# A change to a kernel

A Trainium2 kernel in raw Bass. Each change is traced through the code before it is run; then its result is given, and at the end why.

## The inputs

From the reference program:

~~~python
D_MODEL = 1024
BATCH = 1
SEQ = 512
DEPTH = 1
DEC_BATCH = 8
DEC_SEQ = 8
PAST_LEN = 4096
PAGE_SIZE = 128
HG_HEADS = 8
HG_DK = D_MODEL // HG_HEADS
HG_DV = HG_DK
HG_WIDTH = HG_HEADS * HG_DK
HG_CHUNK = 32
NSA_HEADS = 16
NSA_HD = D_MODEL // NSA_HEADS
NSA_KV_HEADS = 4
NSA_GROUP = NSA_HEADS // NSA_KV_HEADS
NSA_WIDTH = NSA_HEADS * NSA_HD
KV_WIDTH = NSA_KV_HEADS * NSA_HD
N_NSA_BRANCH = 3
CMP_BLOCK = 32
SEL_BLOCK = 64
SEL_TOPK = 8
WINDOW = 512
Q_BLOCK = 128
SEL_Q_BLOCK = 64
FORCE_BONUS = 1.0e4
ATT_SCALE = NSA_HD ** -0.5
N_BRANCH = 2
D_FF = 2816
CONV_W = 3
EPS = 1e-6
NEG = -1e30
IN_SPLITS = (HG_WIDTH,) * 4 + (NSA_WIDTH,) + (KV_WIDTH,) * 6 + (NSA_HEADS * N_NSA_BRANCH, N_BRANCH * D_MODEL)
IN_COLS = sum(IN_SPLITS)
IN_OFFSETS = [int(o) for o in np.cumsum(IN_SPLITS)[:-1]]
kernel_name = 'hybrid_hgrn2_nsa_convffn_step'
_drawn_inputs = setup_inputs
def setup_inputs(seed: int = 0) -> dict:
    key = jax.random.key(seed)
    ks = jax.random.split(key, 24)
    f32 = jnp.float32
    n_pages = PAST_LEN // PAGE_SIZE
    n_used = DEC_BATCH * n_pages
    n_pool = (5 * n_used + 3) // 4
    wb = min(WINDOW, PAST_LEN)
    nrm = lambda k, shape, s: jax.random.normal(k, shape, f32) * s
    page_table = jax.random.permutation(ks[0], n_pool)[:n_used].reshape(DEC_BATCH, n_pages).astype(jnp.int32)
    return {
        'x_prompt': nrm(ks[1], (BATCH, SEQ, D_MODEL), 1.0),
        'x_sample': nrm(ks[2], (DEC_BATCH, DEC_SEQ, D_MODEL), 1.0),
        'cache_cmp_kv': nrm(ks[3], (DEPTH, n_pool, PAGE_SIZE, 2, NSA_KV_HEADS, NSA_HD), 1.0),
        'cache_sel_kv': nrm(ks[4], (DEPTH, n_pool, PAGE_SIZE, 2, NSA_KV_HEADS, NSA_HD), 1.0),
        'page_table': page_table,
        'state_win_kv': nrm(ks[5], (DEPTH, DEC_BATCH, wb, 2, NSA_KV_HEADS, NSA_HD), 1.0),
        'state_hgrn': nrm(ks[6], (DEPTH, DEC_BATCH, HG_HEADS, HG_DK, HG_DV), 0.5),
        'state_conv': nrm(ks[7], (DEPTH, DEC_BATCH, CONV_W - 1, 2 * D_FF), 1.0),
        'w_in': nrm(ks[8], (DEPTH, D_MODEL, IN_COLS), D_MODEL ** -0.5),
        'hg_lb_logits': nrm(ks[9], (DEPTH + 1, HG_WIDTH), 0.1),
        'hg_norm_g': 1.0 + nrm(ks[10], (DEPTH, HG_DV), 0.05),
        'w_out': nrm(ks[11], (DEPTH, D_MODEL, D_MODEL), D_MODEL ** -0.5),
        'w_up': nrm(ks[12], (DEPTH, D_MODEL, 2 * D_FF), D_MODEL ** -0.5),
        'conv_w': nrm(ks[13], (DEPTH, CONV_W, 2 * D_FF), 0.5),
        'conv_b': nrm(ks[14], (DEPTH, 2 * D_FF), 0.01),
        'w_down': nrm(ks[15], (DEPTH, D_FF, D_MODEL), D_FF ** -0.5),
        'g_pre_mix': 1.0 + nrm(ks[16], (DEPTH, D_MODEL), 0.05),
        'g_post_mix': 1.0 + nrm(ks[17], (DEPTH, D_MODEL), 0.05),
        'g_pre_ffn': 1.0 + nrm(ks[18], (DEPTH, D_MODEL), 0.05),
        'g_post_ffn': 1.0 + nrm(ks[19], (DEPTH, D_MODEL), 0.05),
    }
def setup_inputs(seed=0):
    import zlib
    import numpy as np
    out = dict(_drawn_inputs(seed))
    spreads = {}
    factors = {'conv_b': 6.082}
    for name, (base, spread) in spreads.items():
        noise = np.random.default_rng([zlib.crc32(name.encode()), seed]).standard_normal(out[name].shape)
        drawn = base * np.exp(spread * noise) if base else spread * noise
        out[name] = __import__('jax').numpy.asarray(drawn.astype(out[name].dtype))
    for name, factor in factors.items():
        out[name] = (out[name] * factor).astype(out[name].dtype)
    return out
~~~

## The kernel

This version passes the check below. Parts that the changes do not touch are left out, as marked.

~~~python
import numpy as np
import concourse.bass as bass
from concourse import mybir
from contextlib import ExitStack
F32 = mybir.dt.float32
BF16 = mybir.dt.bfloat16
U32 = mybir.dt.uint32
I32 = mybir.dt.int32
ALU = mybir.AluOpType
ACT = mybir.ActivationFunctionType
AX = mybir.AxisListType
P = 128
D = 1024
T = 512
SB = 8
ST = 8
S = SB * ST
N = T + S
NHF = N // 2
KD = D // P
PT = T // P
TT = PT + 1
# ... lines 23 to 27 left out
NH, G, R, HD = 16, 4, 4, 64
KV = G * HD
BR = 3
CB = 32
PB = T // CB
NPG = 32
SELB = 64
NSB = NPG * P // SELB
WIN = 512
FF = 2816
NF = FF // P
EPS = 1e-6
NEG = -1.0e30
BONUS = 1.0e4
SCALE = HD ** -0.5
WB = 256
O_HQ, O_HF, O_HI, O_HG, O_NQ, O_KV = 0, D, 2 * D, 3 * D, 4 * D, 5 * D
O_NG = O_KV + 6 * KV
O_MG = O_NG + NH * BR
C_KS, C_VS, C_KW, C_VW = 2 * KV, 3 * KV, 4 * KV, 5 * KV
NSLOT = 4
U_KV = 4 * HH
U_KT = U_KV + 18
U_CM = U_KT + 4
U_NQ = U_CM + 1
U_NG = U_NQ + 8
U_MG = U_NG + 1
U_UP = U_MG + 16
B_KV = 4 * HH
B_NQ = B_KV + 6
B_NG = B_NQ + 4
B_MG = B_NG + 1
B_WO = B_MG + 8
B_UP = B_WO + 4
B_DN = B_UP + NF
DN_T = [(0, 4), (4, 4), (8, 4), (12, 4), (16, 4), (20, 2)]
PGC = 4
# ... lines 65 to 71 stand in the diff
def build(nc, x_p, x_s, cache_c, cache_s, ptab, win_kv, st_hg, st_cv, w_in, lb_lg, hg_g, w_out, w_up,
          conv_w, conv_b, w_down, g_pm, g_qm, g_pf, g_qf,
          y_p, y_s, cmp_p, cmp_s, sel_p, sel_s, win_p, win_s, hgo_p, hgo_s, cv_p, cv_s):
    ctx = ExitStack()
    with ctx:
        def sb(name, shape, dt=F32):
            return ctx.enter_context(nc.sbuf_tensor(name, shape, dt))
        def sem(name):
            return ctx.enter_context(nc.semaphore(name))
        ident = sb("ident", [P, P])
        identb = sb("identb", [P, P], BF16)
        ones = sb("ones", [P, P])
        zerob = sb("zerob", [P, P], BF16)
        swap = sb("swap", [P, P])
        penf = sb("penf", [P, P])
        penb = sb("penb", [P, P], BF16)
        hmask = sb("hmask", [P, P])
        hmask_s = sb("hmask_s", [S, S])
        scanm = sb("scanm", [P, N])
        cmask = sb("cmask", [P, CPT])
        cmask_s = sb("cmask_s", [S, SB])
        amean = sb("amean", [P, CPT])
        avm = sb("avm", [P, PT, R, CB])
        cm01 = sb("cm01", [P, PT, PB])
        cpen = sb("cpen", [P, PT, PB])
        rmat = sb("rmat", [P, G * ST])
        rmatT = sb("rmatT", [G * ST, P])
        rep8 = sb("rep8", [ST, P])
        c16 = sb("c16", [ST, 2, ST])
        pen8 = sb("pen8", [P, 2, ST])
        pnew = sb("pnew", [P, SB, S])
        epsc = sb("epsc", [P, 1])
        prow = sb("prow", [33, P])
        par = sb("par", [P, 33])
        cpar = sb("cpar", [P, 4, 2 * NF])
# ... lines 107 to 128 left out
        def view(n, start=None):
            a = at[0] if start is None else start
            at[0] = a + n
            assert at[0] <= M, (at[0], M)
            return mem[:, a:a + n]
# ... lines 134 to 136 left out
        wring = view(NSLOT * KD * WB)
        wslot = [wring[:, s * KD * WB:(s + 1) * KD * WB] for s in range(NSLOT)]
        cmt = view(SB * 2 * KV).rearrange("p (b c) -> p b c", c=2 * KV)
        a_kvt = at[0]
        kvt = view(TT * 6 * KV).rearrange("p (i c) -> p i c", c=6 * KV)
        a_r = at[0]
        CROW = 4 * 2 * KV
        cring = [view(CROW, a_kvt + i * CROW) for i in range(3)]
        cpart = view(2 * KV)
        at[0] = a_r
        qb, gb, eb, rb, fb, xb = [[view(N) for _ in range(2)] for _ in range(6)]
        vt = [view(TT * P).rearrange("p (i c) -> p i c", c=P) for _ in range(2)]
        vm = [view(CPT * P).rearrange("p (c v) -> p c v", v=P) for _ in range(2)]
        vms = view(SB * P).rearrange("p (b v) -> p b v", v=P)
        att = view(T).rearrange("p (i t) -> p i t", t=P)
        att_s = view(S)
        ktok = view(T).rearrange("p (i t) -> p i t", t=P)
        ktok_s = view(P)
        dec = [view(NCH + SB) for _ in range(2)]
        st = view((NCH + 1) * P).rearrange("p (c v) -> p c v", v=P)
        s0s = [view(SB * P).rearrange("p (b v) -> p b v", v=P) for _ in range(2)]
        s1s = view(SB * P).rearrange("p (b v) -> p b v", v=P)
        at[0] = a_r
        xt = [view(D) for _ in range(2)]
        xn = [view(D) for _ in range(2)]
        junk = view(D)
        crow = view(4 * P).rearrange("p (a c) -> p a c", c=P)
        at[0] = a_r
        onsa = view(KD * N).rearrange("p (k n) -> p k n", n=N)
        kT = view(4 * N).rearrange("p (b g n) -> p b g n", b=2, g=2)
        kcz = view(4 * PB).rearrange("p (g e c) -> p g e c", g=2, e=2)
        qbd = view(SB * 2 * S).rearrange("p (b g q) -> p b g q", b=SB, g=2)
        a_vcz = at[0]
        vcz = view(G * R * HD).rearrange("p (g r d) -> p g r d", g=G, r=R)
        a_d = at[0]
        nqT = view(KD * N).rearrange("p (k n) -> p k n", n=N)
        pr = [view(T) for _ in range(4)]
        pT = [view(T).rearrange("p (j t) -> p j t", t=P) for _ in range(4)]
        pcw = view(NH * PB).rearrange("p (h c) -> p h c", c=PB)
        pcm = view(NH * CB).rearrange("p (h c) -> p h c", c=CB)
        pcT = [view(T).rearrange("p (g t) -> p g t", t=P) for _ in range(2)]
        at[0] = a_d
# ... lines 179 to 189 stand in the diff
        pTs.append(view(PGC * P).rearrange("p (j q) -> p j q", q=P))
        assert at[0] <= a_kvt + PT * 6 * KV
        at[0] = a_vcz
        psm, psg, pscT = view(P), view(P), [view(P) for _ in range(2)]
        pair, imp, imr, pen32 = view(NSB), view(NSB + 1), view(NSB + 1), view(NSB + 1)
        penq = [view(NSB + 1) for _ in range(2)]
        assert at[0] <= a_d
        a_x1 = a_kvt - SB * 2 * KV
        at[0] = a_x1
        x1 = view(TT * D).rearrange("p (i c) -> p i c", c=D)
        gqm, gqf = view(D), view(D)
        a_f = at[0]
        xr = [view(D) for _ in range(2)]
        hn = [view(D) for _ in range(2)]
        assert at[0] <= a_r
        at[0] = a_r + KD * N
        mgb = [view(N) for _ in range(2)]
        junk2 = view(D)
        at[0] = a_f
        gT = view(NF * N).rearrange("p (j n) -> p j n", n=N)
        EXS = 2 + T
        EXT = EXS + SB * (ST + 2)
        ext = [[view(EXT) for _ in range(2)] for _ in range(2)]
        CVW = EXT - 2
        cva = [[view(EXT) for _ in range(2)] for _ in range(2)]
        sge = [view(EXT) for _ in range(2)]
        cog = [view(2 * (2 + 2 * SB)) for _ in range(2)]
        NCO = 2 + 2 * SB
        cvx = view(2 * FF)
        cvi, cvo = cvx[0:2 * SB, :], cvx[32:32 + NCO, :]
        fo = view(TT * 512, a_ohg).rearrange("p (i c) -> p i c", c=512)
        junk3 = view(D)
        ftmp = view(512)
        ps = ctx.enter_context(nc.psum_tensor("ps", [P, 8, 512], F32))
        par_in = sem("par_in")
# ... lines 225 to 234 left out
        w_in_s = [sem(f"w_in{i}") for i in range(NSLOT)]
# ... lines 236 to 292 left out
        pg_k = [sem(f"pg_k{i}") for i in range(NKR)]
        pg_v = [sem(f"pg_v{i}") for i in range(NVR)]
# ... lines 295 to 303 left out
        epT_ok = sem("epT_ok")
        epv_ok = sem("epv_ok")
        eo_ok = sem("eo_ok")
# ... lines 307 to 315 left out
        c10_ok = sem("c10_ok")
        pq_ok = sem("pq_ok")
# ... lines 318 to 350 left out
        def wcols(b):
            s = wslot[b % NSLOT]
# ... lines 353 to 359 left out
            if b < B_NG:
                gp, rp = divmod(b - B_NQ, 2)
# ... lines 362 to 378 left out
            h, q = divmod(b - B_DN, len(DN_T))
# ... lines 380 to 383 left out
        landed, n_in = [], [0] * NSLOT
        for b in range(B_ALL):
            n_in[b % NSLOT] += 16 * len(wcols(b))
            landed.append(n_in[b % NSLOT])
# ... lines 388 to 391 left out
        def block_used(b):
# ... lines 393 to 406 left out
            h, q = divmod(b - B_DN, len(DN_T))
# ... lines 408 to 411 left out
        UNITS = [(i, h, br) for i in range(PT) for h in range(NH) for br in range(2)]
# ... lines 413 to 416 left out
        kland, kcount = [], [0] * NKR
        for kq in range(SB * (NPC + 1)):
            kcount[kq % NKR] += 16 * (PGC if kq % (NPC + 1) < NPC else 1)
            kland.append(kcount[kq % NKR])
        vland, vcount = [], [0] * NVR
        for kq in range(SB * (NPC + 1)):
            vcount[kq % NVR] += 16 * (PGC if kq % (NPC + 1) < NPC else 1)
            vland.append(vcount[kq % NVR])
# ... lines 425 to 430 left out
        def _(sp):
            for k, a in enumerate((g_pm, g_pf)):
                sp.dma_start(prow[8 * k:8 * k + 8, :], a.rearrange("l (k p) -> (l k) p", p=P)).then_inc(par_in, 16)
            sp.dma_start(prow[16:32, :], lb_lg.rearrange("l (k p) -> (l k) p", p=P)).then_inc(par_in, 16)
            sp.dma_start(prow[32:33, :], hg_g).then_inc(par_in, 16)
            sp.dma_start(crow[0:2 * NF, 0:3, :], conv_w.rearrange("l w (c p) -> (l c) w p", p=P)).then_inc(par_in, 16)
            sp.dma_start(crow[0:2 * NF, 3, :], conv_b.rearrange("l (c p) -> (l c) p", p=P)).then_inc(par_in, 16)
            sp.dma_start(ptb[:, :], ptab.rearrange("(o b) j -> o (b j)", o=1)).then_inc(pt_in, 16)
            for i in range(TT):
                wait(sp, xn_ok, i - 1)
                sp.dma_start(xt[i % 2][0:TR[i], :], xrows(i)).then_inc(x_in[i % 2], 16)
            def weights(b):
                if b >= NSLOT:
                    sp.wait_ge(*block_used(b - NSLOT))
                for dst, src in wcols(b):
                    sp.dma_start(dst, src).then_inc(w_in_s[b % NSLOT], 16)
            for b in range(B_MG):
                weights(b)
            sp.wait_ge(gate_ok, 1)
            sp.dma_start(gate_d, gate[0:S, PT, :]).then_inc(gate_out, 16)
            sp.wait_ge(gate_out, 16)
            for h in range(NH):
                sp.dma_start(gateq[h * ST:(h + 1) * ST, :, :],
                             gate_d.rearrange("(b t) c -> t b c", t=ST)[:, :, h * BR:(h + 1) * BR]).then_inc(gq_in, 16)
            sp.wait_ge(pt_in, 80)
            sp.wait_ge(proj, U_NG + 1)
            sp.wait_ge(pv_ok, NU)
            sp.wait_ge(qbd_ok, 1)
            def page(b, j):
                return sp.value_load(ptb[0:1, b * NPG + j:b * NPG + j + 1], min_val=0, max_val=cache_s.shape[1] - 1)
            def loads(kq, ring, sems, what):
                b, c = divmod(kq, NPC + 1)
                slot = kq % len(ring)
                if c < NPC:
                    for j in range(PGC):
                        p = page(b, c * PGC + j)
                        sp.dma_start(ring[slot][:, j, :], pages[bass.ds(p, 1), :, what, :].rearrange("n r c -> (n r) c")).then_inc(sems[slot], 16)
# ... lines 468 to 474 stand in the diff
                    loads(kq, kring, pg_k, 0)
                m = kq - VD
                if m >= 0:
                    if m >= NVR:
                        bb, cc = divmod(m - NVR, NPC + 1)
                        sp.wait_ge(epv_ok, NC * bb + cc + 1)
                    loads(m, vring, pg_v, 1)
            sp.wait_ge(epv_ok, NC * SB)
            sp.wait_ge(eo_ok, SB)
            sp.wait_ge(ons_ok, 1)
            sp.dma_start(gqm, g_qm.to_broadcast([P, D])).then_inc(par_in, 16)
            sp.dma_start(gqf, g_qf.to_broadcast([P, D])).then_inc(par_in, 16)
            sp.dma_start(cvi, st_cv.rearrange("l b w c -> (l b w) c")).then_inc(cvi_in, 16)
            for b in range(B_MG, B_UP):
                weights(b)
            for i in range(TT):
                wait(sp, x1_ok, i - 1)
                sp.dma_start(xr[i % 2][0:TR[i], :], xrows(i)).then_inc(xr_in[i % 2], 16)
            for b in range(B_UP, B_ALL):
                weights(b)
            sp.wait_ge(cvo_ok, NF)
            sp.dma_start(cv_p.rearrange("l b w c -> (l b w) c"), cvo[0:2, :]).then_inc(y_out, 16)
            sp.dma_start(cv_s.rearrange("l b w c -> (l b w) c"), cvo[2:NCO, :]).then_inc(y_out, 16)
            for i in range(TT):
                sp.wait_ge(y_ok, i + 1)
                dst = y_p.rearrange("b t c -> (b t) c")[i * P:(i + 1) * P, :] if i < PT else y_s.rearrange("b t c -> (b t) c")
                sp.dma_start(dst, x1[0:TR[i], i, :]).then_inc(y_out, 16)
            sp.wait_ge(y_out, 16 * (TT + 2))
            sp.wait_ge(kvo_out, 16 * (5 + SB))
            sp.wait_ge(hgo_out, 32 * HH)
            sp.wait_ge(win_out, 16 * SB)
        @block.gpsimd
        def _(pool):
            g = nc.gpsimd
# ... lines 509 to 512 left out
            for v, x in ((ident, 0.0), (ones, 1.0), (penf, 0.0), (hmask, 1.0), (hmask_s, 1.0), (scanm, 1.0),
                         (cmask, 1.0), (cmask_s, 1.0), (cm01, 1.0), (c16, 0.0), (epsc, EPS), (pnew, NEG), (zerob, 0.0)):
# ... lines 515 to 539 left out
            def gather(n):
                for _ in range(n):
# ... lines 542 to 544 left out
                    wait(pool, cg_used, k - 2)
                    b, q = divmod(k, 8)
# ... lines 547 to 550 left out
            for h in range(HH + 1):
                if h < HH:
                    wait(pool, ohg_ok, h - 1)
                    pool.dma_start(s0s[h % 2], st_hg[0, :, h, :, :].rearrange("b k v -> k b v")).then_inc(s0_in[h % 2], 16)
                if h > 0:
# ... lines 556 to 558 left out
                    for i in range(PT):
                        wait(pool, u_ok, 6 * (o - 1) + i + 3 if i < 2 else 6 * o + i - 1)
                        g.tensor_tensor(vm[i % 2], vo[:, i, :].unsqueeze(1).to_broadcast([P, CPT, P]),
                                        cmask[:, :].unsqueeze(2).to_broadcast([P, CPT, P]), ALU.mult).then_inc(vm_ok, 1)
                    wait(pool, u_ok, 6 * o)
# ... lines 564 to 575 left out
            for n, (i, h, br) in enumerate(UNITS):
# ... lines 577 to 586 left out
            for j in range(NF):
                pool.wait_ge(ext_ok, j + 1)
                wait(pool, cot_ok, j - 1)
# ... lines 590 to 596 left out
        def _(act):
# ... lines 598 to 619 left out
            def h_ef(h):
                u = 4 * h
                unit(u)
                wait(act, ohg_ok, h - 1)
# ... lines 624 to 658 left out
            def kv_rows(u):
                b, k = divmod(u - U_KV, 3)
                unit(u)
                c0 = b * KV
                if k < 2:
                    ins = a.activation(kvt[:, 2 * k:2 * k + 2, c0:c0 + KV], ps[:, 2 * (u % 2):2 * (u % 2) + 2, 0:KV], ACT.Copy)
                else:
                    ins = a.activation(kvt[0:S, PT, c0:c0 + KV], ps[0:S, 2 * (u % 2), 0:KV], ACT.Copy)
# ... lines 667 to 697 left out
            for k, (op, os) in enumerate(((cmp_p, cmp_s), (sel_p, sel_s), (win_p, None))):
                c0 = 2 * KV * k
                act.dma_start(op[0, 0].rearrange("(i p) h g d -> p i (h g d)", p=P), kvt[:, 0:PT, c0:c0 + 2 * KV]).then_inc(kvo_out, 16)
                if os is not None:
                    act.dma_start(os[0].rearrange("b t h g d -> (b t) (h g d)"), kvt[0:S, PT, c0:c0 + 2 * KV]).then_inc(kvo_out, 16)
            for b in range(SB):
                act.dma_start(win_s[0, b, WIN - ST:WIN].rearrange("w h g d -> w (h g d)"),
                              kvt[b * ST:(b + 1) * ST, PT, C_KW:C_KW + 2 * KV]).then_inc(kvo_out, 16)
            act.wait_ge(ohg_ok, HH)
            act.wait_ge(hgo_out, 32 * HH)
            for u in range(U_KT, U_CM):
                br, gp = divmod(u - U_KT, 2)
                unit(u)
                a.activation(kT[:, br, gp, 0:T], ps[:, 2 * (u % 2), :], ACT.Copy)
                a.activation(kT[:, br, gp, T:N], ps[:, 2 * (u % 2) + 1, 0:S], ACT.Copy).then_inc(kT_ok, 1)
# ... lines 713 to 728 left out
            for n in range(NU + TLAG):
                if n < NU:
                    i, h, br = UNITS[n]
                    w = (i + 1) * P
                    act.wait_ge(nm_ok, n + 1)
                    wait(act, t_ok, n - 3)
# ... lines 735 to 737 left out
                if m >= 0:
                    i, h, br = UNITS[m]
# ... lines 740 to 742 left out
                    wait(act, pv_ok, m - 3)
# ... lines 744 to 753 left out
            def e_c7(b):
                act.wait_ge(c7_ok, b + 1)
                if b >= 2:
                    act.wait_ge(epv_ok, NC * (b - 2) + 1)
                a.activation(pscT[b % 2], cbank(b)[:, 384:512], ACT.Copy).then_inc(c10_ok, 1)
# ... lines 759 to 774 left out
            for s in range(NC * SB + LAG):
                b, c = divmod(s, NC)
                if b < SB and c <= NPC:
                    kq = b * (NPC + 1) + c
                    act.wait_ge(ek_ok, kq + 1)
                    if kq >= 2:
                        bb, cc = divmod(kq - 2, NPC + 1)
                        act.wait_ge(es_ok, NC * bb + cc + 1)
                    a.activation(kTs[kq % 2], ps[:, 0:2, :], ACT.Copy).then_inc(ekT_ok, 1)
                m = s - LAG
                if m >= 0:
                    bb, cc = divmod(m, NC)
                    act.wait_ge(et_ok, m + 1)
                    wait(act, epv_ok, m - 1)
                    src = ps[:, 4 + m % 2, :].rearrange("p (j q) -> p j q", q=P)
                    if cc < NC - 1:
                        ins = a.activation(pTs[m % 2], src, ACT.Copy)
                    else:
                        ins = a.activation(pTs[m % 2][0:S, 0:2, :], src[0:S, 0:2, :], ACT.Copy)
                    ins.then_inc(epT_ok, 1)
# ... lines 795 to 801 left out
                if c == NC - 1 and b < SB:
# ... lines 803 to 805 left out
            for u in range(U_MG, U_UP):
                unit(u)
                wait(act, u_hT, u - U_MG - 1)
# ... lines 809 to 828 left out
            for j in range(NF):
                act.wait_ge(cin_ok, j + 1)
                wait(act, g_ok, j - 1)
                wait(act, cog_ok, j - 1)
# ... lines 833 to 847 left out
            for h in range(2):
                for i in range(TT):
# ... lines 850 to 852 left out
                    wait(act, fo_ok, TT * h + i)
# ... lines 854 to 861 left out
        def _(dve):
# ... lines 863 to 877 left out
            v.tensor_copy(identb[:, :], ident[:, :])
# ... lines 879 to 909 left out
            def norm_tile(i):
                n = TR[i]
                dve.wait_ge(rs_ok, i + 1)
                wait(dve, xtr_ok, i - 1)
# ... lines 914 to 928 left out
            def rowsum(n):
                for _ in range(n):
# ... lines 931 to 933 left out
                    b, q = divmod(k, 8)
                    dve.wait_ge(cg_in[k % 3], 16 * (k // 3 + 1))
                    out = cmt[:, b, :] if q == 0 else cpart
# ... lines 937 to 939 left out
                    if q:
                        link(v.tensor_tensor(cmt[:, b, :], cmt[:, b, :], cpart, ALU.add))
# ... lines 942 to 983 left out
            def states(h):
                d = dec[h % 2]
                wait(dve, hgo_out, 32 * h)
# ... lines 987 to 1039 left out
            for r in range(R):
                ins = v.tensor_copy(vcz[CB * r:CB * r + CB, :, r, :], ps[CB * r:CB * r + CB, b0 + 1, 0:KV].rearrange("p (g d) -> p g d", g=G))
# ... lines 1042 to 1059 left out
            def c_scores(i):
                wait(dve, cpr_ok, i)
# ... lines 1062 to 1069 left out
            def c_probs(i):
# ... lines 1071 to 1076 left out
                wait(dve, cpt_ok, i)
                v.tensor_tensor(pcm[:, :, 0:PB], pcw, cst1[:, 2, :].unsqueeze(2).to_broadcast([P, NH, PB]), ALU.mult).then_inc(cpr_ok, 1)
            def pair_out(k):
                i, hp = divmod(k, NH // 2)
# ... lines 1081 to 1085 left out
            for n in range(NU + VLAG + 1):
                if n < NU:
                    i, h, br = UNITS[n]
                    dve.wait_ge(sc_ok, n + 1)
                    wait(dve, p_ok, n - 3)
                    v.tensor_reduce(nmx[:, n % 4:n % 4 + 1], ps[:, n % 3, 0:(i + 1) * P], AX.X, ALU.max, negate=True).then_inc(nm_ok, 1)
                m = n - 1
                if 0 <= m < NU:
                    i, h, br = UNITS[m]
                    dve.wait_ge(p_ok, m + 1)
                    link(v.reciprocal(ssm[:, m % 4:m % 4 + 1], ssm[:, m % 4:m % 4 + 1]))
                    wait(dve, pn_ok, m - 3)
                    v.tensor_tensor(cfa[:, m % 4:m % 4 + 1], ssm[:, m % 4:m % 4 + 1], gv[:, i, h, 1 + br:2 + br], ALU.mult).then_inc(cf_ok, 1)
# ... lines 1099 to 1108 left out
                v.tensor_reduce(cst2[:, 0:1], cbank(b)[:, 256:384], AX.X, ALU.max, negate=True).then_inc(c4_ok, 1)
            def e_c6(b):
                dve.wait_ge(c5_ok, b + 1)
                link(v.reciprocal(cst2[:, 2:3], cst2[:, 1:2]))
                link(v.tensor_scalar(psm, psm, cst2[:, 2:3], None, ALU.mult))
                wait(dve, c7_ok, b)
                v.tensor_scalar(psg, psm, gateq[:, b, 0:1], 1.0 / CB, ALU.mult, ALU.mult)
                pv2 = psm.rearrange("p (s c) -> p s c", c=2)
                v.tensor_tensor(pair, pv2[:, :, 0], pv2[:, :, 1], ALU.add).then_inc(c6_ok, 1)
            def e_c8(b):
                q = G * ST
                dve.wait_ge(c7_ok, b + 1)
                dve.wait_ge(c10_ok, b + 1)
                wait(dve, c9_ok, b)
                v.memset(imp[0:q, NSB:NSB + 1], BONUS)
                v.tensor_copy(imp[0:q, 1:NSB], cbank(b)[0:q, 1:NSB])
                link(v.tensor_scalar(imp[0:q, 0:1], cbank(b)[0:q, 0:1], BONUS, None, ALU.add))
                link(v.max(out=est[0:q, 0, 24:32], in_=imp[0:q, :]))
                link(v.match_replace(out=imr[0:q, :], in_to_replace=est[0:q, 0, 24:32], in_values=imp[0:q, :], imm_value=-1.0))
                link(v.tensor_tensor(pen32[0:q, :], imr[0:q, :], imp[0:q, :], ALU.is_equal))
                v.tensor_scalar(pen32[0:q, :], pen32[0:q, :], NEG, None, ALU.mult).then_inc(c8_ok, 1)
            def e_c10(b):
                dve.wait_ge(c9_ok, b + 1)
                v.tensor_copy(penq[b % 2], cbank(b)[:, 64:64 + NSB + 1]).then_inc(pq_ok, 1)
                dve.wait_ge(pq_ok, b + 1)
            def e_out(b):
                dve.wait_ge(epv_ok, NC * (b + 1))
                for e in range(2):
                    src = ps[64 * e:64 * e + 64, 6 + b % 2, 0:P].rearrange("p (g q) -> p g q", g=2)
                    ins = v.tensor_copy(osb[64 * e:64 * e + 64, b, :, :], src[:, :, e * R * ST:(e + 1) * R * ST])
                ins.then_inc(eo_ok, 1)
            dve.wait_ge(pv_ok, NU)
            dve.wait_ge(kvo_out, 16 * (5 + SB))
            dve.wait_ge(gq_in, 16 * NH)
            e_c4(0)
# ... lines 1144 to 1150 stand in the diff
                    x = est[:, b % 2, :]
                    dve.wait_ge(es_ok, s + 1)
                    if c == 0 and b >= 2:
                        dve.wait_ge(et_ok, NC * (b - 1))
                    dve.wait_ge(v_dn, n_v[0])
                    bank = ps[:, 2 + s % 2, :]
                    if c < NPC:
                        link(v.tensor_tensor(w[:, c * 512:(c + 1) * 512].rearrange("p (s k) -> p s k", k=SELB),
                                             bank.rearrange("p (s k) -> p s k", k=SELB),
                                             penq[b % 2][:, 8 * c:8 * c + 8].unsqueeze(2).to_broadcast([P, 8, SELB]), ALU.add))
                        v.tensor_reduce(x[:, c:c + 1], w[:, c * 512:(c + 1) * 512], AX.X, ALU.max).then_inc(esc_ok, 1)
                    elif c == NPC:
                        v.tensor_tensor(w[:, SELW:SELW + ST], bank[:, 0:ST], pen8[:, 1, :], ALU.add)
                        link(v.tensor_copy(w[:, SELW + ST:SELW + WIN], bank[:, ST:WIN]))
                        v.tensor_reduce(x[:, 10:11], w[:, SELW:SELW + WIN], AX.X, ALU.max).then_inc(esc_ok, 1)
                    else:
                        mark(v.tensor_tensor(w[:, NPG * P:SELW], bank[:, 0:S], pnew[:, b, :], ALU.add))
                        link(v.tensor_tensor(w[:, SELW + WIN:SCW], bank[:, S:2 * S], pnew[:, b, :], ALU.add))
                        mark(v.tensor_reduce(x[:, 8:9], w[:, NPG * P:SELW], AX.X, ALU.max))
                        v.tensor_reduce(x[:, 11:12], w[:, SELW + WIN:SCW], AX.X, ALU.max).then_inc(esc_ok, 1)
                        dve.wait_ge(esc_ok, s + 1)
                        v.tensor_reduce(x[:, 12:13], x[:, 0:9], AX.X, ALU.max, negate=True)
                        v.tensor_reduce(x[:, 13:14], x[:, 10:12], AX.X, ALU.max, negate=True).then_inc(enm_ok, 1)
                if c == 1 and 0 < b <= SB:
                    y = est[:, (b - 1) % 2, :]
                    dve.wait_ge(eex_ok, b)
                    link(v.tensor_reduce(y[:, 20:21], y[:, 14:19], AX.X, ALU.add))
                    link(v.reciprocal(y[:, 20:21], y[:, 20:21]))
                    link(v.reciprocal(y[:, 21:22], y[:, 19:20]))
                    v.tensor_tensor(y[:, 20:22], y[:, 20:22], gateq[:, b - 1, 1:3], ALU.mult).then_inc(ecf_ok, 1)
                if b + 1 < SB:
                    if c == 4:
                        e_c4(b + 1)
                    if c == 5:
                        e_c6(b + 1)
                    if c == 7:
# ... lines 1187 to 1193 stand in the diff
            for e in range(2):
                for gp in range(2):
                    for r in range(R):
                        h = 4 * (2 * gp + e) + r
                        d = 64 * (h % 2)
                        src = osb if h % 2 == e else ps[:, 0, :].rearrange("p (b g q) -> p b g q", b=SB, g=2)
                        ins = v.tensor_copy(onsa[d:d + 64, h // 2, T:N].rearrange("p (b t) -> p b t", t=ST),
                                            src[d:d + 64, :, gp, r * ST:(r + 1) * ST])
            ins.then_inc(ons_ok, 1)
            for u in range(U_MG, U_UP):
                k = u - U_MG
                j = k % KD
                m = mgb[u % 2]
                dve.wait_ge(mge_ok, k + 1)
                link(v.tensor_scalar(m, m, 1.0, None, ALU.add))
                link(v.reciprocal(m, m))
                if k < KD:
                    v.tensor_tensor(ohg[:, j, :], ohg[:, j, :], m, ALU.mult).then_inc(u_hT, 1)
                else:
                    if k == KD:
                        dve.wait_ge(ons_ok, 1)
                        dve.wait_ge(u_hT, KD)
                    link(v.tensor_tensor(m, onsa[:, j, :], m, ALU.mult))
                    v.tensor_tensor(ohg[:, j, :], ohg[:, j, :], m, ALU.add).then_inc(u_hT, 1)
            dve.wait_ge(par_in, 16 * 8)
            for i in range(TT + 1):
                if i < TT:
                    n = TR[i]
                    w = WSEQ.index(("wo", i)) % 4
                    dve.wait_ge(rs_ok, TT + 2 * i + 1)
                    dve.wait_ge(xr_in[i % 2], 16 * (i // 2 + 1))
                    wait(dve, xtr_ok, TT + i - 1)
                    hv = hn[i % 2][0:n]
                    link(v.scalar_tensor_tensor(hv.rearrange("p (a c) -> p a c", a=2), ps[0:n, 2 * w:2 * w + 2, :],
                                                st_rs[0:n, 1, i:i + 1], gqm[0:n].rearrange("p (a c) -> p a c", a=2), ALU.mult, ALU.mult))
# ... lines 1229 to 1234 left out
            for j in range(NF):
                dve.wait_ge(ext_ok, j + 1)
                wait(dve, g_ok, j - 1)
# ... lines 1238 to 1274 left out
        def _(pe):
            t = nc.tensor
            def weights(b):
                pe.wait_ge(w_in_s[b % NSLOT], landed[b])
            def banks_free(u):
# ... lines 1280 to 1282 left out
                if o < U_KV:
                    h, k = divmod(o, 4)
# ... lines 1285 to 1311 left out
            def rows(u, k3, b):
                banks_free(u)
                w = wslot[b % NSLOT].rearrange("p (k c) -> p k c", c=WB)
# ... lines 1315 to 1320 left out
            def wcol(b, m):
                w = wslot[b % NSLOT].rearrange("p (k c) -> p k c", c=WB)
# ... lines 1323 to 1350 left out
            for i in range(TT):
                pe.wait_ge(xn_ok, i + 1)
                wait(pe, hT_ok, i - 1)
                transposes(i, i % 2, xn[i % 2])
            def h_keys(h):
                e, x = eb[h % 2], xb[h % 2]
                pe.wait_ge(kq_ok, h + 1)
                wait(pe, ohg_ok, h)
# ... lines 1359 to 1381 left out
            def h_out(h):
# ... lines 1383 to 1385 left out
                for i in range(PT):
                    pe.wait_ge(st_ok, 5 * h + i + 1)
                    t.matmul(ps[:, 7, i * P:(i + 1) * P], vv[:, i, :], att[:, i, :], start=True, stop=False,
                             skip_group_check=True)
                    for c in range(CPT):
                        k = i * CPT + c
                        if k:
                            t.matmul(ps[:, 7, k * CH:(k + 1) * CH], st[:, k, :], r[:, k * CH:(k + 1) * CH], start=False,
                                     stop=(c == CPT - 1), skip_group_check=True)
                t.matmul(ps[:, 6, 192:192 + S], vv[0:S, PT, :], att_s[0:S, :], start=True, stop=False, skip_group_check=True)
                pe.wait_ge(s0_in[h % 2], 16 * (h // 2 + 1))
                for b in range(SB):
                    mm = t.matmul(ps[:, 6, 192 + b * ST:192 + (b + 1) * ST], s0s[h % 2][:, b, :], r[:, T + b * ST:T + (b + 1) * ST],
                                  start=False, stop=(b == SB - 1), skip_group_check=True)
# ... lines 1400 to 1406 left out
            def kv_unit(u):
                b, k = divmod(u - U_KV, 3)
# ... lines 1409 to 1424 left out
            for u in range(U_KT, U_CM):
                br, gp = divmod(u - U_KT, 2)
                c0 = (C_KS, C_KW)[br] + gp * P
                banks_free(u)
                for i in range(TT):
                    n = TR[i]
                    mm = t.transpose(ps[:, 2 * (u % 2) + i // PT, (i % PT) * P:(i % PT) * P + n], kvt[0:n, i, c0:c0 + P], ident[0:n, 0:n])
# ... lines 1432 to 1434 left out
            for gp in range(2):
                for i in range(PT):
                    t.matmul(ps[:, b0, gp * PB + i * CPT:gp * PB + (i + 1) * CPT], kvt[:, i, gp * P:(gp + 1) * P], amean[:, :],
                             start=True, stop=True)
            for i in range(PT):
                mm = t.matmul(ps[:, b0 + 1, 0:KV], avm[:, i, :, :].rearrange("p r c -> p (r c)"), kvt[:, i, KV:2 * KV],
# ... lines 1441 to 1450 left out
            w = wslot[B_NG % NSLOT][:, 0:KD * NH * BR].rearrange("p (k c) -> p k c", c=NH * BR)
# ... lines 1452 to 1470 left out
            def values(m):
                i, h, br = UNITS[m]
# ... lines 1473 to 1476 left out
                if br == 0:
                    if h == 0:
                        pe.wait_ge(cpT_ok, i + 1)
                    if h % 2 == 0:
                        wait(pe, on_ok, k - 1)
                    t.matmul(out, vcz[:, g, h % R, :], pcT[i % 2][:, g, :], start=True, stop=False, skip_group_check=True)
                pe.wait_ge(pT_ok, m + 1)
                c0 = (C_VS, C_VW)[br] + g * HD
                for j in range(i + 1):
                    mm = t.matmul(out, kvt[:, j, c0:c0 + HD], pT[m % 4][:, j, :], start=False, stop=(br == 1 and j == i),
                                  skip_group_check=True)
# ... lines 1488 to 1494 left out
            for n in range(NU + VLAG):
                if n < NU:
                    i, h, br = UNITS[n]
                    gp, e, tile = head(h)
                    w = (i + 1) * P
                    wait(pe, p_ok, n - 2)
                    wait(pe, nm_ok, n - 2)
                    t.matmul(ps[:, n % 3, 0:w], nqT[64 * e:64 * e + 64, tile, i * P:w], kT[64 * e:64 * e + 64, br, gp, 0:w],
                             start=True, stop=False, skip_group_check=True)
                    t.matmul(ps[:, n % 3, i * P:w], identb[:, :], penb[:, :], start=False, stop=True, skip_group_check=True)\
                        .then_inc(sc_ok, 1)
                m = n - TLAG
                if 0 <= m < NU:
                    i, h, br = UNITS[m]
                    if m % q == 0:
                        c_transposes(i)
                    pe.wait_ge(pn_ok, m + 1)
                    wait(pe, pT_ok, m - 1)
                    for j in range(i + 1):
                        mm = t.transpose(ps[:, 3 + m % 2, j * P:(j + 1) * P], pr[m % 4][:, j * P:(j + 1) * P], ident[:, :])
                    mm.then_inc(t_ok, 1)
                m = n - VLAG
                if m >= 0:
                    values(m)
                if n % q == q - 6 and n < NU - 6:
                    c_scores(n // q + 1)
            def e_c1(b):
                wait(pe, eo_ok, b - 2)
                for gp in range(2):
                    mm = t.transpose(cbank(b)[:, gp * P:(gp + 1) * P], cmt[:, b, gp * P:(gp + 1) * P], ident[:, :])
                mm.then_inc(c1_ok, 1)
            def e_c3(b):
                pe.wait_ge(c2_ok, b + 1)
                for gp in range(2):
                    mm = t.matmul(cbank(b)[64 * gp:64 * gp + 64, 256:384], qbd[:, b, gp, :], kcs[:, gp, :], start=True, stop=True)
                mm.then_inc(c3_ok, 1)
            def e_c7(b):
                pe.wait_ge(c6_ok, b + 1)
                t.transpose(cbank(b)[:, 384:512], psg, ident[:, :])
                t.matmul(cbank(b)[0:G * ST, 0:NSB], rmat[:, :], pair, start=True, stop=True).then_inc(c7_ok, 1)
# ... lines 1535 to 1540 stand in the diff
            e_c3(0)
            e_c7(0)
            e_c9(0)
            pe.wait_ge(p_ok, NU)
            for s in range(NC * SB + LAG):
                b, c = divmod(s, NC)
                m = s - LAG
                bb, cc = divmod(m, NC)
                keys = b < SB and c <= NPC
                kq = b * (NPC + 1) + c
                if keys:
                    pe.wait_ge(pg_k[kq % NKR], kland[kq])
                    wait(pe, ekT_ok, kq)
                    for gp in range(2):
                        for j in range(PGC):
                            mm = t.transpose(ps[:, gp, j * P:(j + 1) * P], kring[kq % NKR][:, j, gp * P:(gp + 1) * P], ident[:, :])
                    mm.then_inc(ek_ok, 1)
                if m >= 0:
                    pe.wait_ge(epn_ok, NP * bb + min(cc // 2, NP - 1) + 1)
                    wait(pe, epT_ok, m - 1)
                    if cc < NC - 1:
                        o = cc * 512 if cc < NPC else SELW
                        for j in range(PGC):
                            mm = t.transpose(ps[:, 4 + m % 2, j * P:(j + 1) * P], sc[bb % 2][:, o + j * P:o + (j + 1) * P], ident[:, :])
                    else:
# ... lines 1566 to 1571 stand in the diff
                        out = ps[64 * gp:64 * gp + 64, 2 + s % 2, :]
                        if keys:
                            if gp == 0:
                                pe.wait_ge(ekT_ok, kq + 1)
                            mm = t.matmul(out, qbd[:, b, gp, :], kTs[kq % 2][:, gp, :], start=True, stop=True)
                        else:
# ... lines 1578 to 1609 stand in the diff
                    if c == 4:
                        e_c3(b + 1)
                    if c == 6:
# ... lines 1613 to 1618 stand in the diff
            for u in range(U_MG, U_UP):
                b = B_MG + (u - U_MG) // 2
                if (u - U_MG) % 2 == 0:
                    weights(b)
                feature(u, wcol(b, (u - U_MG) % 2))
            pe.wait_ge(u_hT, 2 * KD)
            for idx, (what, i) in enumerate(WSEQ):
                w = idx % 4
                if idx >= 4:
                    ww, j = WSEQ[idx - 4]
                    pe.wait_ge(x1_ok if ww == "wo" else hT_ok, j + 1 if ww == "wo" else TT + j + 1)
                n = TR[i]
                if what == "tr":
                    pe.wait_ge(xn_ok, TT + i + 1)
                    transposes(i, w, hn[i % 2])
                    continue
                for b in range(B_WO, B_UP):
                    if i == 0:
                        weights(b)
                for a in range(2):
                    for k in range(KD):
                        ws = wslot[(B_WO + k // 2) % NSLOT].rearrange("p (k c) -> p k c", c=D)
                        mm = t.matmul(ps[0:n, 2 * w + a, :], ohg[:, k, i * P:i * P + n], ws[:, k % 2, a * 512:(a + 1) * 512],
                                      start=(k == 0), stop=(k == KD - 1))
                mm.then_inc(wo_ok, 1)
            def cin(j):
                wait(pe, ext_ok, j - 1)
                for x in range(2):
                    mm = t.transpose(ps[:, 4 + j % 2, x * 2 * SB:(x + 1) * 2 * SB], cvi[:, x * FF + j * P:x * FF + (j + 1) * P],
                                     ident[0:2 * SB, 0:2 * SB])
                mm.then_inc(cin_ok, 1)
            def cot(j):
                pe.wait_ge(cog_ok, j + 1)
                wait(pe, cvo_ok, j - 1)
                for x in range(2):
# ... lines 1654 to 1673 left out
            for h in range(2):
                if h == 1:
                    pe.wait_ge(cvo_ok, NF)
                for q, (k0, nk) in enumerate(DN_T):
                    b = B_DN + h * len(DN_T) + q
                    weights(b)
                    ws = wslot[b % NSLOT].rearrange("p (k c) -> p k c", c=512)
# ... lines 1681 to 1712 left out
~~~

## The check

Each version is built for the chip and then run in the instruction-level simulator with its race detector on. The run must end, and the outputs must be finite and agree with the reference within bounds. A version can fail by a data race, a semaphore race, a deadlock, NaN or inf, wrong values, a read of memory that it has not written, or a refusal by the build. The simulator fills memory that was never written with NaN and refuses most reads of bytes that still belong to an earlier tile. The race detector takes semaphore waits and drains, with what follows from them, as order. Queue order serves between TensorE's matmuls and transposes, except in the row-tile case below; on another engine it does not order a compute instruction's write after an earlier compute instruction's read, whatever the distance. It also counts as data races, when nothing orders them, two engines on one PSUM bank and 32-partition quadrant, reads included; two matmuls from different row tiles of one tiling mode into one bank and quadrant; and two Pool instructions in which different Q7 cores both read or both write the same 16 partitions, the cores being counted from each operand's start partition. A wait on an engine's compute instruction covers its earlier compute instructions. Most reads of SBUF or PSUM bytes last written under another tensor's name are refused, padding included.

## Change 1, to the kernel above

~~~diff
--- before.py
+++ after.py
@@ -65,7 +65,7 @@
 NPC = NPG // PGC
 NC = NPC + 2
 LAG = NC + 3
-NKR, NVR = 3, 8
+NKR, NVR = 6, 5
 def wait(eng, semaphore, value):
     if value > 0:
         eng.wait_ge(semaphore, value)
@@ -179,11 +179,13 @@
         SELW = NPG * P + S
         SCW = SELW + WIN + S
         sc = [view(SCW), None]
-        kring = [view(PGC * KV).rearrange("p (g c) -> p g c", c=KV) for _ in range(NKR)]
+        NEAR = 3
+        ering = [view(PGC * KV).rearrange("p (g c) -> p g c", c=KV) for _ in range(NEAR)]
         kTs = [view(2 * PGC * P).rearrange("p (g n) -> p g n", g=2) for _ in range(2)]
         pTs = [view(PGC * P).rearrange("p (j q) -> p j q", q=P)]
-        vring = [wring[:, s * PGC * KV:(s + 1) * PGC * KV].rearrange("p (g c) -> p g c", c=KV)
-                 for s in range(2 * NSLOT)]
+        ering += [wring[:, s * PGC * KV:(s + 1) * PGC * KV].rearrange("p (g c) -> p g c", c=KV)
+                  for s in range(NKR + NVR - NEAR)]
+        kring, vring = ering[0:NKR], ering[NKR:]
         sc[1] = view(SCW, a_kvt)
         osb = view(SB * 2 * G * ST).rearrange("p (b g q) -> p b g q", b=SB, g=2)
         kcs = view(2 * P).rearrange("p (g n) -> p g n", g=2)
@@ -468,7 +470,7 @@
                 else:
                     sp.dma_start(ring[slot][:, :, :], winr[b].rearrange("(j p) h c -> p j h c", p=P)[:, :, what, :])\
                       .then_inc(sems[slot], 16)
-            VD = 7
+            VD = 15
             for kq in range(SB * (NPC + 1) + VD):
                 if kq < SB * (NPC + 1):
                     wait(sp, ek_ok, kq - NKR + 1)
@@ -1144,7 +1146,7 @@
             e_c6(0)
             e_c8(0)
             e_c10(0)
-            for s in range(NC * SB + LAG + 1):
+            for s in range(NC * SB + LAG + 2):
                 b, c = divmod(s, NC)
                 w = sc[b % 2]
                 if b < SB:
@@ -1187,7 +1189,7 @@
                         e_c8(b + 1)
                     if c == 9:
                         e_c10(b + 1)
-                m = s - LAG - 1
+                m = s - LAG - 2
                 if m >= 0 and m % NC == NC - 1:
                     e_out(m // NC)
             dve.wait_ge(sw_ok, 1)
@@ -1535,6 +1537,33 @@
             def e_c9(b):
                 pe.wait_ge(c8_ok, b + 1)
                 t.matmul(cbank(b)[:, 64:64 + NSB + 1], rmatT[:, :], pen32[0:G * ST, :], start=True, stop=True).then_inc(c9_ok, 1)
+            def e_values(m):
+                bb, cc = divmod(m, NC)
+                ob = 6 + bb % 2
+                if cc == 0:
+                    wait(pe, eo_ok, bb - 1)
+                    pe.wait_ge(c10_ok, bb + 1)
+                    pe.wait_ge(pq_ok, min(bb + 2, SB))
+                    t.matmul(ps[:, ob, 0:P], identb[:, :], zerob[:, :], start=True, stop=False, skip_group_check=True)
+                    for gp in range(2):
+                        t.matmul(ps[:, ob, gp * S:(gp + 1) * S], cmt[:, bb, KV + gp * P:KV + (gp + 1) * P],
+                                 pscT[bb % 2][:, gp * S:(gp + 1) * S], start=False, stop=False, skip_group_check=True)
+                pe.wait_ge(epT_ok, m + 1)
+                if cc <= NPC:
+                    vq = bb * (NPC + 1) + cc
+                    pe.wait_ge(pg_v[vq % NVR], vland[vq])
+                for gp in range(2):
+                    out = ps[:, ob, gp * S:(gp + 1) * S]
+                    if cc <= NPC:
+                        for j in range(PGC):
+                            mm = t.matmul(out, vring[vq % NVR][:, j, gp * P:(gp + 1) * P], pTs[m % 2][:, j, gp * S:(gp + 1) * S],
+                                          start=False, stop=False, skip_group_check=True)
+                    else:
+                        for br in range(2):
+                            c0 = (C_VS, C_VW)[br] + gp * P
+                            mm = t.matmul(out, kvt[0:S, PT, c0:c0 + P], pTs[m % 2][0:S, br, gp * S:(gp + 1) * S],
+                                          start=False, stop=(br == 1), skip_group_check=True)
+                mm.then_inc(epv_ok, 1)
             pe.wait_ge(on_ok, PT * NH // 2)
             pe.wait_ge(qbd_ok, 1)
             e_c1(0)
@@ -1566,6 +1595,8 @@
                         for j, o in enumerate((NPG * P, SELW + WIN)):
                             mm = t.transpose(ps[0:S, 4 + m % 2, j * P:(j + 1) * P], sc[bb % 2][:, o:o + S], ident[:, :])
                     mm.then_inc(et_ok, 1)
+                if m >= 1:
+                    e_values(m - 1)
                 if b < SB:
                     wait(pe, esc_ok, s - 1)
                     for gp in range(2):
@@ -1578,32 +1609,6 @@
                             for br in range(2):
                                 mm = t.matmul(out[:, br * S:(br + 1) * S], qbd[:, b, gp, :], kT[:, br, gp, T:N], start=True, stop=True)
                     mm.then_inc(es_ok, 1)
-                if m >= 0:
-                    ob = 6 + bb % 2
-                    if cc == 0:
-                        wait(pe, eo_ok, bb - 1)
-                        pe.wait_ge(c10_ok, bb + 1)
-                        pe.wait_ge(pq_ok, min(bb + 2, SB))
-                        t.matmul(ps[:, ob, 0:P], identb[:, :], zerob[:, :], start=True, stop=False, skip_group_check=True)
-                        for gp in range(2):
-                            t.matmul(ps[:, ob, gp * S:(gp + 1) * S], cmt[:, bb, KV + gp * P:KV + (gp + 1) * P],
-                                     pscT[bb % 2][:, gp * S:(gp + 1) * S], start=False, stop=False, skip_group_check=True)
-                    pe.wait_ge(epT_ok, m + 1)
-                    if cc <= NPC:
-                        vq = bb * (NPC + 1) + cc
-                        pe.wait_ge(pg_v[vq % NVR], vland[vq])
-                    for gp in range(2):
-                        out = ps[:, ob, gp * S:(gp + 1) * S]
-                        if cc <= NPC:
-                            for j in range(PGC):
-                                mm = t.matmul(out, vring[vq % NVR][:, j, gp * P:(gp + 1) * P], pTs[m % 2][:, j, gp * S:(gp + 1) * S],
-                                              start=False, stop=False, skip_group_check=True)
-                        else:
-                            for br in range(2):
-                                c0 = (C_VS, C_VW)[br] + gp * P
-                                mm = t.matmul(out, kvt[0:S, PT, c0:c0 + P], pTs[m % 2][0:S, br, gp * S:(gp + 1) * S],
-                                              start=False, stop=(br == 1), skip_group_check=True)
-                    mm.then_inc(epv_ok, 1)
                 if b + 1 < SB:
                     if c == 3:
                         e_c1(b + 1)
@@ -1613,6 +1618,7 @@
                         e_c7(b + 1)
                     if c == 8:
                         e_c9(b + 1)
+            e_values(NC * SB - 1)
             pe.wait_ge(eo_ok, SB)
             t.matmul(ps[:, 0, :], swap[:, :], osb.rearrange("p b g q -> p (b g q)"), start=True, stop=True).then_inc(sw_ok, 1)
             pe.wait_ge(ons_ok, 1)
~~~

### Trace

1. The hunks, in diff order.
- Constants: `NKR, NVR = 6, 5`, from 3 and 8. These set ring depths and the `pg_k`/`pg_v` counts.
- Buffers: `ering` has 3 slots at the old `kring` place and 8 slices of `wring`. `kring` takes 0..5 and `vring` takes 6..10.
- SP: `VD` goes from 7 to 15.
- DVE: the last-stage loop grows to `NC * SB + LAG + 2`, and `e_out` moves to `m = s - LAG - 2`.
- PE: the value matmuls become `e_values(m)` (banks 6 and 7, `epv_ok`, `eo_ok`, `c10_ok`, `pq_ok`, `epT_ok`, `pg_v`).
- PE: `e_values(m - 1)` is called before the scores of step s, the old block after the scores goes, and `e_values(NC * SB - 1)` follows the loop.

2. Constants: `NPC = 32 // 4 = 8`, `NC = 10`, `LAG = 13`, 72 chunk loads per ring, 80 score steps. A chunk slot holds `PGC * KV` = 1024 elements. `wring` has 4*8*256 = 8192 elements, which is 8 slots, and 6 + 5 - 3 = 8 are cut from it. The three near slots advance `at[0]` as the old `kring` did, so later views keep their offsets. The 11 slots are disjoint. No space or overlap fault here.

3. Could K chunks 3, 4 and 5 land in `wring` while weights are still read? SP first passes `sp.wait_ge(proj, U_NG + 1)` and `sp.wait_ge(pv_ok, NU)`, the same gate that V loads had. At the far end, `weights(B_MG)` comes after `sp.wait_ge(epv_ok, NC * SB)`. The 80th increment follows every K transpose on PE, and a wait covers earlier instructions of that engine. Both ends are closed.

4. Slot reuse and counts. K chunk kq waits for `ek_ok >= kq - 5`, so chunk kq-6 has been transposed. V chunk m waits for the values of chunk m-5, whose index `NC * bb + cc` agrees with the order of `epv_ok`. `kland` and `vland` use the same `NKR` and `NVR`, and PE waits for a round's full sum before the next round can be issued. The Trainium skill's DMA page warns about two transfers in flight on one semaphore. Here only the full total of one group is awaited, so no partial count stands in for it.

5. Can `VD = 15` starve PE? Chunk vq of V is issued in SP iteration vq+15, after K chunk vq+15, which needs K chunk vq+9 transposed. For value 0, called at s = 14 (b=1, c=4), K chunk 13 is already transposed, and 9 suffices. For value 5 (s = 19) the last K chunk is 17, against 14 needed. For value 6 (s = 20) it is 18, against 15. For value 8 (s = 22) it is 20, against 17. In the other direction, K chunk kq follows the V load kq-16, which needs the values of chunk kq-21. At kq = 21 (s = 23) that is value 0, done at s = 14. From kq = 72 on, only V waits remain. SP does not close a cycle.

6. `pTs` and the transpose banks. ACT's copy for m waits for `et_ok >= m + 1` and `epv_ok >= m - 1`, that is, values m-2, issued in PE's previous step. PE in the step of m issues transposes m, then values m-1, which need `epT_ok >= m`, the copy ACT made for the previous step. At m = 0 no value is due. At m = 1 value 0 is due. At m = 79 value 78 is due, and 79 comes after the loop. All 80 values are issued once, and `pTs[m % 2]` is not overwritten before its reader finishes.

7. `pscT` reuse: ACT's `e_c7(b)` needs `epv_ok >= NC * (b - 2) + 1`. For b = 2, value 0 is issued at s = 14, while PE's `e_c7(2)` comes at s = 16. That order holds. For `e_values(0)` the `pq_ok >= 2` wait is met by `e_c10(1)` in DVE step 9, after `e_c9(1)` in PE step 8. This also holds.

8. Next, the release of the output bank. Last value of block 0 is index 9. Formerly it was issued at s = 9 + 13 = 22; now `e_values(9)` is called when m = 10, s = 23. The DVE drain `e_out(0)` had `s - LAG - 1 = 9`, s = 23; now `s - 15 = 9` gives s = 24.

9. Who waits for that drain? `def e_c1(b): wait(pe, eo_ok, b - 2)`, called as `if c == 3: e_c1(b + 1)` at the end of a PE step. The first trips are s = 3 (`e_c1(1)`, value -1) and s = 13 (`e_c1(2)`, value 0), neither of which waits. At s = 23, b = 2 and c = 3, `e_c1(3)` waits for `eo_ok >= 1`. Does DVE reach `e_out(0)` without help from PE beyond step 23?

10. In DVE trip s = 24, `divmod(24, 10)` gives b = 2, which is below 8, so the body starts with `dve.wait_ge(es_ok, s + 1)`, that is, `es_ok >= 25`. PE increments `es_ok` once per step with b < SB. After its step-23 scores the count is 24. The 25th comes from the scores of PE step 24, behind the `eo_ok` wait of `e_c1(3)` in program order. `e_out(0)` stands at the end of DVE trip 24, after that `es_ok` wait and also after `e_c4(3)` at c = 4.

11. So PE at the end of step 23 waits for `eo_ok >= 1`, and DVE at the head of trip 24 waits for `es_ok >= 25`. The printed increment of `eo_ok` is only in `e_out`, and that of `es_ok` only in this PE loop. The old placement gave `e_out(0)` in DVE trip 23, whose `es_ok >= 24` was met before `e_c1(3)` was reached. Placing the values ahead of the scores does not help, because epv 10 is available but the drain is one DVE trip late.

12. Operands of the moved matmuls are the same shapes on the same engine, writing fp32 PSUM, so nothing new is refused there. The end of the DVE loop, s = 94, gives m = 79 and `e_out(7)`, which would be in range if reached.

13. Weighing: rings, landing counts, SP order and buffer reuse all close. The cycle of step 11 depends only on program order and semaphore counts, so it occurs on every schedule. The forecast is that PE and DVE stop for ever at PE step 23, before any output row is written.

Verdict before the run: it deadlocks (chance of passing: 2 in 100).

### Result

The version deadlocked.

~~~text
DeadlockException: Deadlock detected!
simulate(): machine quiescent with 22 timeline(s) still parked — deadlock:
  core 0 I-10293: parked on SemWait { wait: SyncWait { sync_type: semaphore, id: 199, ant_name: Some("c1_ok"), wait_mode: sem_ge_imm, wait_value: Some(4), wait_reg: None }, receive_overhead_ns: 8 }
  core 0 I-13779: parked on SemWait { wait: SyncWait { sync_type: semaphore, id: 189, ant_name: Some("es_ok"), wait_mode: sem_ge_imm, wait_value: Some(25), wait_reg: None }, receive_overhead_ns: 11 }
  core 0 I-19002: parked on SemWait { wait: SyncWait { sync_type: semaphore, id: 198, ant_name: Some("eo_ok"), wait_mode: sem_ge_imm, wait_value: Some(1), wait_reg: None }, receive_overhead_ns: 29 }
  core 0 I-2388: parked on SemWait { wait: SyncWait { sync_type: semaphore, id: 187, ant_name: Some("ek_ok"), wait_mode: sem_ge_imm, wait_value: Some(23), wait_reg: None }, receive_overhead_ns: 0 }
  core 0 I-8855: parked on SemWait { wait: SyncWait { sync_type: semaphore, id: 193, ant_name: Some("ecf_ok"), wait_mode: sem_ge_imm, wait_value: Some(3), wait_reg: None }, receive_overhead_ns: 35 }
[cut]
~~~

## Trying a fix

Steps 10 and 11 found it: the `eo_ok` wait for 1 is PE's in `e_c1(3)`, and the `es_ok` wait for 25 is DVE's at trip 24. The drain must come one trip earlier; delaying `e_c1` would also move its consumers.

~~~diff
--- before.py
+++ after.py
@@ -1190,5 +1190,5 @@
                     if c == 9:
                         e_c10(b + 1)
-                m = s - LAG - 2
+                m = s - LAG - 1
                 if m >= 0 and m % NC == NC - 1:
                     e_out(m // NC)
~~~

`e_out(0)` moves to DVE trip 23, which needs `es_ok` 24 and `epv_ok` 10. PE gives both in step 23 before `e_c1(3)`, and every later block repeats this ten steps on. `e_out(7)` falls in trip 93 and is met by the values after the PE loop; trip 94 has m = 80 and drains nothing. The remaining risk is a second fault in the rings or in left-out ACT waits, which the deadlock hid; the traced counts make it small. Chance of passing: 90 in 100.

The patched version passed the check.

The run confirms that restoring the drain's trip removes the stop; the patched version was not run on a chip. It cures the fault, giving up only the drain's later trip and leaving trip 94 empty. "must come one trip earlier" is too strong: `e_out` ahead of trip 24's `es_ok` wait would serve. "every later block" is false: `e_c1` waits on drains of blocks 0 to 4. The ring and `e_values` hunks were not tested alone.

## Why change 1 failed

The rule is that a wait can end only if its increment does not lie behind a wait that itself needs something later in the first engine's program order. It comes from the code's program order and semaphore counts. Before the change, `m = s - LAG - 1` kept each drain in a trip whose head `es_ok` wait, where the trip has one, PE had already met when it asked for that drain. The cycle needs only program order and counts, so a chip should hang too; that was not run.

The trace in hindsight. The forecast was right, and for the real cause: steps 8 to 11 decided it.

One clause is false. Step 13 says the stop comes "before any output row is written", but DVE passes `dve.wait_ge(kvo_out, 16 * (5 + SB))`, 208, before its loop. The ACT stores of `cmp_p`, `sel_p`, `win_p` and others have therefore landed.

The ring, landing-count and `VD` doubts of steps 2 to 7 are settled for the simulator by the patched version, which keeps those edits and passes. Step 3 rested partly on `block_used` and `wcols` lines left out. No second fault showed.

To carry over. When a drain on one engine is moved a trip later in a software-pipelined loop, compare the other engine's first wait on that drain with the waits at the head of the drain's new trip, using real counts.
